# A change to a kernel

A Trainium2 kernel in Tile for eight cores. Each change is traced through the code before it is run; then its result is given, and at the end why.

## The inputs

From the reference program:

~~~python
D_MODEL = 1024
BATCH = 1
SEQ = 512
DEPTH = 2
CHUNK = 64
Q_BLOCK = 128
EPS = 1e-6
D_PLE = 256
D_FF = 2816
A_HEADS = 8
A_KV_HEADS = 2
A_HEAD_DIM = 64
A_WINDOW = 128
A_WINDOW_CHUNKS = A_WINDOW // CHUNK
S5_CH = 256
S5_GROUP = 16
S5_GROUPS = S5_CH // S5_GROUP
S5_STATE = 64
C_HEADS = 8
C_HEAD_DIM = 64
C_Q_RANK = 256
C_KV_RANK = 128
IDX_HEADS = 4
IDX_DIM = 64
TOPK_MAX = 256
D_HEADS = 4
D_HEAD_DIM = 64
EV_WIDTHS = (A_HEADS * A_HEAD_DIM, A_KV_HEADS * A_HEAD_DIM, A_KV_HEADS * A_HEAD_DIM, S5_CH)
EV_IN = A_HEADS * A_HEAD_DIM + 2 * A_KV_HEADS * A_HEAD_DIM + S5_CH
EV_OUT = A_HEADS * A_HEAD_DIM + S5_CH
OD_WIDTHS = (C_Q_RANK, C_KV_RANK, IDX_DIM, IDX_HEADS,
             2 * D_HEADS * D_HEAD_DIM, 2 * D_HEADS * D_HEAD_DIM, 2 * D_HEADS * D_HEAD_DIM)
OD_IN = C_Q_RANK + C_KV_RANK + IDX_DIM + IDX_HEADS + 6 * D_HEADS * D_HEAD_DIM
OD_OUT = C_HEADS * C_HEAD_DIM + 2 * D_HEADS * D_HEAD_DIM
kernel_name = 'hybrid_streaming_encoder'
~~~

The reference program's inputs, by name, type and shape, before any split over the cores:

~~~text
x: bfloat16 [1, 512, 1024]
p: bfloat16 [2, 1, 512, 256]
norms: bfloat16 [2, 4, 1024]
ffn_w_gate: bfloat16 [2, 2, 1024, 2816]
ffn_w_up: bfloat16 [2, 2, 1024, 2816]
ffn_w_down: bfloat16 [2, 2, 2816, 1024]
ple_w_gate: bfloat16 [2, 1024, 1024]
ple_w_proj: bfloat16 [2, 256, 1024]
ev_w_in: bfloat16 [1, 1024, 1024]
ev_w_out: bfloat16 [1, 768, 1024]
a_sinks: bfloat16 [1, 8]
s5_lam_re: bfloat16 [1, 16, 64]
s5_lam_im: bfloat16 [1, 16, 64]
s5_log_dt: bfloat16 [1, 16]
s5_b_re: bfloat16 [1, 16, 64, 16]
s5_b_im: bfloat16 [1, 16, 64, 16]
s5_c_re: bfloat16 [1, 16, 16, 64]
s5_c_im: bfloat16 [1, 16, 16, 64]
s5_d: bfloat16 [1, 16, 16]
s5_w_glu: bfloat16 [1, 256, 256]
od_w_in: bfloat16 [1, 1024, 1988]
od_w_out: bfloat16 [1, 1024, 1024]
c_q_norm: bfloat16 [1, 256]
c_kv_norm: bfloat16 [1, 128]
c_w_uq: bfloat16 [1, 256, 512]
c_w_uk: bfloat16 [1, 128, 8, 64]
c_w_uv: bfloat16 [1, 128, 8, 64]
c_w_qidx: bfloat16 [1, 256, 256]
d_lam_q1: bfloat16 [1, 64]
d_lam_k1: bfloat16 [1, 64]
d_lam_q2: bfloat16 [1, 64]
d_lam_k2: bfloat16 [1, 64]
d_head_norm: bfloat16 [1, 128]
final_norm: bfloat16 [1024]
~~~

## The kernel

This version passes the check below. Parts that the changes do not touch are left out, as marked.

~~~python
import math
from concourse import mybir
import concourse.bass as bass
from concourse.masks import make_identity
from concourse.kernels.custom_comms.mesh import tile_mesh_allgather_device, tile_mesh_alltoall_device
RG = [list(range(8))]
ALL = ("core_a", "core_b", "hbm")
BF = mybir.dt.bfloat16
F16 = mybir.dt.float16
F32 = mybir.dt.float32
I32 = mybir.dt.int32
AF = mybir.ActivationFunctionType
OP = mybir.AluOpType
AX = mybir.AxisListType
EPS = 1e-6
NEG = -1e30
LAM_INIT = 0.8 - 0.6 * math.exp(-0.3)
# ... lines 18 to 25 left out
def kernel(tc, ins, outs):
    nc = tc.nc
    out = outs[0]
    V, S, G, T = nc.vector, nc.scalar, nc.gpsimd, nc.tensor
# ... lines 30 to 32 left out
    with es:
        cpool = es.enter_context(tc.sbuf_pool(name="const", bufs=1))
        wpool = es.enter_context(tc.sbuf_pool(name="wts", bufs=1))
        work = es.enter_context(tc.sbuf_pool(name="work", bufs=1))
        psp = es.enter_context(tc.psum_pool(name="ps", bufs=1))
        def PS(tag="ms"):
            return psp.tile([128, 512], F32, name="ps_" + tag, tag=tag, bufs={"gu": 4, "dn": 2, "ms": 2}[tag])
        def mm(o, l, r, start, stop):
            return T.matmul(o, l, r, start=start, stop=stop)
        def W(shape, dt=F32, name="w", bufs=1, tag=None):
            return work.tile(shape, dt, name=name, tag=tag or name, bufs=bufs)
        W0 = W
        def C(shape, dt=F32, name="c"):
            return cpool.tile(shape, dt, name=name)
        xt = W([64, 1024], BF, "xt", tag="t2a")
        nc.sync.dma_start(out=xt[:], in_=ins["x"][0])
        DEPI = mybir.DependencyInfo(mybir.DependencyClass.Sync, mybir.DependencyReason.DATA)
        def load(dst, src, after=None):
            d = nc.sync.dma_start(out=dst, in_=src)
            if after is not None:
                tc.add_manual_dep(d.ins, after.ins.name, DEPI, reason="pace")
            return d
        def alloc_ffn():
            return (wpool.tile([128, 8, 352], BF, name="wg", bufs=2), wpool.tile([128, 8, 352], BF, name="wu", bufs=2),
                    wpool.tile([128, 3, 1024], BF, name="wd", bufs=2))
        def load_gu(n, w, after=None):
            i, s_ = n // 2, n % 2
            load(w[0][:], ins["ffn_w_gate"][i, s_].rearrange("(k p) f -> p k f", p=128), after)
            load(w[1][:], ins["ffn_w_up"][i, s_].rearrange("(k p) f -> p k f", p=128), after)
        def load_d(n, w, after=None):
            src = ins["ffn_w_down"][n // 2, n % 2]
            load(w[2][:, 0:2, :], src[0:256].rearrange("(k p) f -> p k f", p=128), after)
            load(w[2][0:96, 2, :], src[256:352], after)
        rowsA = W([9, 1024], BF, "rowsA", tag="t2b")
        load(rowsA[0:8, :], ins["norms"].rearrange("i n d -> (i n) d"))
        load(rowsA[8:9, :], ins["final_norm"][:].unsqueeze(0))
        ffw = {0: alloc_ffn()}
        load_gu(0, ffw[0])
        setup_pool = tc.sbuf_pool(name="setup", bufs=1)
        sp_ = setup_pool.__enter__()
        def WS(shape, dt=F32, name="w", bufs=1, tag=None):
            return sp_.tile(shape, dt, name=name, tag=tag or name, bufs=bufs)
        rowsB = WS([22, 128], BF, "rowsB")
        load(rowsB[0:8, :], ins["s5_lam_re"][0].rearrange("(j g) n -> j (g n)", g=2))
        load(rowsB[8:16, :], ins["s5_lam_im"][0].rearrange("(j g) n -> j (g n)", g=2))
        load(rowsB[16:18, :], ins["s5_d"][0].rearrange("(c g) p -> c (g p)", c=2))
        load(rowsB[18:20, :], ins["c_q_norm"][0].rearrange("(c p) -> c p", c=2))
        load(rowsB[20:21, :], ins["c_kv_norm"][:])
        load(rowsB[21:22, :], ins["d_head_norm"][:])
        ldt = WS([128, 8], BF, "ldt")
        sinkb = WS([128, 4], BF, "sinkb")
        ld = ins["s5_log_dt"][0].rearrange("(j g) -> g j", g=2)
        sk = ins["a_sinks"][0].rearrange("(g m) -> g m", g=2)
        for g2 in range(2):
            load(ldt[64 * g2:64 * g2 + 64, :], ld[g2:g2 + 1, :].broadcast_to([64, 8]))
        bnat = WS([128, 2, 8, 16], BF, "bnat")
        cnat = WS([128, 2, 2, 64], BF, "cnat")
        pt = WS([64, 2, 256], BF, "pt")
        lamv = WS([128, 4, 64], BF, "lamv")
# ... lines 92 to 98 stand in the diff
            load_d(0, ffw[0], after)
            for n, (b, c) in enumerate([("s5_b_re", "s5_c_re"), ("s5_b_im", "s5_c_im")]):
                load(bnat[:, n], ins[b][0].rearrange("(j g) n p -> (g n) j p", g=2), after)
                load(cnat[:, n], ins[c][0].rearrange("(c g) p n -> (g p) c n", c=2), after)
            for g2 in range(2):
                load(sinkb[64 * g2:64 * g2 + 64, :], sk[g2:g2 + 1, :].broadcast_to([64, 4]), after)
            load(pt[:], ins["p"][:, 0].rearrange("i t d -> t i d"), after)
            for i in range(2):
                load(wplp[i], ins["ple_w_proj"][i].rearrange("(k p) f -> p k f", p=128), after)
            evi = ins["ev_w_in"][0].rearrange("(k p) f -> p k f", p=128)
            load(wevin[:, :, 512:1024], evi[:, :, 512:1024], after)
            for n, nm in enumerate(["d_lam_q1", "d_lam_k1", "d_lam_q2", "d_lam_k2"]):
                load(lamv[:, n, :], ins[nm][:].broadcast_to([128, 64]), after)
        def loads_b(after):
            evi = ins["ev_w_in"][0].rearrange("(k p) f -> p k f", p=128)
            for g2 in range(2):
                for m in range(4):
                    load(wevin[:, :, 128 * m + 64 * g2:128 * m + 64 * g2 + 64],
                         evi[:, :, 256 * g2 + 64 * m:256 * g2 + 64 * m + 64], after)
            load(wglu[:], ins["s5_w_glu"][0].rearrange("(k p) f -> p k f", p=128), after)
            wo = ins["ev_w_out"][0]
            for g2 in range(2):
                load(wevout[64 * g2:64 * g2 + 64, 0:4, :], wo[256 * g2:256 * g2 + 256].rearrange("(m d) f -> d m f", d=64), after)
            load(wevout[:, 4:6, :], wo[512:768].rearrange("(c p) f -> p c f", p=128), after)
        idf = C([128, 128], F32, "idf")
        make_identity(nc, idf[:])
        idb = C([128, 128], BF, "idb")
        V.tensor_copy(idb[:], idf[:])
        idh = C([128, 128], F16, "idh")
        V.tensor_copy(idh[:], idf[:])
        onesf = C([128, 128], F32, "onesf")
        V.memset(onesf[:], 1.0)
        nhalf = C([128, 1], F32, "nhalf")
        V.memset(nhalf[:], -0.5)
        cinv = C([128, 3], F32, "cinv")
        invn = {}
        for n_, v_ in enumerate((1024, 256, 128)):
            V.memset(cinv[:, n_:n_ + 1], 1.0 / v_)
            invn[v_] = cinv[:, n_:n_ + 1]
        h = [W([128, 8, 32], F32, "h%d" % hf, bufs=2) for hf in range(2)]
        psx = PS()
        for k in range(8):
            mm(psx[:, 64 * k:64 * k + 64], xt[:, 128 * k:128 * k + 128], idb[0:64, 0:64], True, True)
        pv = psx[:].rearrange("p (k t) -> p k t", k=8)
        for hf in range(2):
            V.tensor_copy(h[hf][:], pv[:, :, 32 * hf:32 * hf + 32])
        gT = C([128, 8, 9], F32, "gT")
        psg = PS()
# ... lines 147 to 153 stand in the diff
            v = W([128, 1], F32, "v" + nm, bufs=2)
# ... lines 155 to 160 stand in the diff
            mm(ps2[:, 0:T_], onesf[0:T_, :], d[0:T_, 0:T_], True, True)
            return ps2[:, 0:T_]
        def norm_half(hf, gi, hi, lo, full=None):
            ht = h[hf]
            sq = W([128, 8, 32], F32, "sq%d" % hf)
            S.activation(sq[:], ht[:], AF.Square)
            hg = W([128, 8, 32], F32, "hg%d" % hf)
            V.tensor_mul(hg[:], ht[:], gT[:, :, gi:gi + 1].broadcast_to([128, 8, 32]))
            r = rstd_bc([sq[:, k, :] for k in range(8)], 1024, 32, "n%d" % hf)
            hn = full if full is not None else W([128, 8, 32], F32, "hn%d" % hf)
            V.tensor_mul(hn[:], hg[:], r.unsqueeze(1).broadcast_to([128, 8, 32]))
            if hi is not None:
                S.copy(hi, hn[:])
            if lo is not None:
                return V.tensor_sub(lo, hn[:], hi)
        last = [None]
        def ffn_front(hf, gi, nj):
            sn = W([128, nj, 8, 32], F16, "sn%d_%d" % (hf, nj), tag="sn%d" % hf)
            last[0] = norm_half(hf, gi, sn[:, 0], sn[:, 1] if nj == 2 else None)
            ev = W([128, 8, nj, 8, 32], F16, "ev%d_%d" % (hf, nj), tag="er%d" % hf)
            tile_mesh_allgather_device(tc, ev[:].rearrange("p r j k t -> p r (j k t)"), sn[:].rearrange("p j k t -> p (j k t)"),
                                       "R p f -> S p R f", replica_groups=RG, stream="h%d" % hf)
            return ev
        def ffn_mid(hf, ev, w, nj, hooks):
# ... lines 185 to 188 left out
            ah = W([128, 3, 2, 256], F16, "ah%d" % hf)
            for m in range(3):
                M = 128 if m < 2 else 96
                psg, psu = PS("gu"), PS("gu")
                for pt_, wt in ((psg, wg), (psu, wu)):
                    for k in range(8):
                        for j in range(nj):
                            mi_ = mm(pt_[0:M, 0:256], wt[:, k, 128 * m:128 * m + M], ev[:, :, j, k, :],
                                     k == 0 and j == 0, k == 7 and j == nj - 1)
                    if wt is wg:
                        at("g%d" % m, mi_)
                t = W([128, 256], F32, "ft", bufs=2)
                S.activation(t[0:M], psg[0:M, 0:256], AF.Tanh, scale=0.5)
                gs = W([128, 256], F32, "fgs", bufs=2)
                V.scalar_tensor_tensor(gs[0:M], t[0:M], 1.0, psg[0:M, 0:256], OP.add, OP.mult)
                if nj == 2:
                    a = W([128, 256], F32, "fa", bufs=2)
                    V.tensor_mul(a[0:M], gs[0:M], psu[0:M, 0:256])
                    S.copy(ah[0:M, m, 0, :], a[0:M])
# ... lines 208 to 213 left out
            for m2 in range(4):
# ... lines 215 to 226 left out
                if m2 % 2 == 0:
                    S.activation(dst, src, AF.Copy, scale=0.25)
                else:
                    V.tensor_scalar(dst, src, 0.25, None, OP.mult)
                at("d%d" % m2)
            pdt = F32 if nj == 2 else F16
            rc = W([128, 8, 256], pdt, "rc%d_%d" % (hf, nj), tag="er%d" % hf)
            tile_mesh_alltoall_device(tc, rc[:], part[:].rearrange("p s m t -> p s (m t)"), "R p S f -> S p R f",
                                      replica_groups=RG, stream="h%d" % hf)
            return rc
        def ffn_recv(hf, rc):
            red = W([128, 256], F32, "red%d" % hf, tag="sq%d" % hf)
            V.tensor_reduce(red[:], rc[:].rearrange("p r f -> p f r"), AX.X, OP.add)
            hn = W([128, 8, 32], F32, "h%d" % hf, bufs=2)
            V.tensor_add(hn[:], h[hf][:], red[:].rearrange("p (k t) -> p k t", k=8))
            h[hf] = hn
        c = {}
        rT = C([128, 22], F32, "rT")
        def setup_b1():
            pT = WS([128, 2, 2, 64], BF, "pT")
            ps = PS()
            for i in range(2):
                for k in range(2):
                    mm(ps[:, 128 * i + 64 * k:128 * i + 64 * k + 64], pt[:, i, 128 * k:128 * k + 128], idb[0:64, 0:64], True, True)
            V.tensor_copy(pT[:].rearrange("p i k t -> p (i k t)"), ps[:, 0:256])
            c["pp"] = []
            for i in range(2):
                ps = PS()
                for m in range(8):
                    for k in range(2):
                        mm(ps[:, 64 * m:64 * m + 64], wplp[i][:, k, 128 * m:128 * m + 128], pT[:, i, k, :], k == 0, k == 1)
                pp = C([128, 8, 64], F32, "pp%d" % i)
                S.activation(pp[:].rearrange("p k t -> p (k t)"), ps[:], AF.Copy, scale=0.5)
                c["pp"].append(pp)
            sinkT = C([128, 4], F32, "sinkT")
            V.tensor_copy(sinkT[:], sinkb[:])
            c["sink"] = sinkT
            lt = WS([128, 2, 64], F32, "lt")
            V.tensor_mul(lt[:], lamv[:, 0::2, :], lamv[:, 1::2, :])
            ls = WS([128, 2], F32, "ls")
            V.tensor_reduce(ls[:], lt[:], AX.X, OP.add)
            le = WS([128, 2], F32, "le")
            S.activation(le[:], ls[:], AF.Exp)
            lam = C([128, 1], F32, "lam")
            V.tensor_sub(lam[:], le[:, 0:1], le[:, 1:2])
            V.tensor_scalar(lam[:], lam[:], LAM_INIT, None, OP.add)
# ... lines 273 to 279 stand in the diff
            c["qbd"] = qbd
            for nm in ("qbd2", "dqbd"):
                q2 = C([128, 4, 128], F16, nm)
                G.memset(q2[:], 0.0)
                c[nm] = q2
            bigm = W([128, 1024], F32, "bigm", tag="part0")
            V.memset(bigm[:, 0:512], 0.0)
            V.memset(bigm[:, 512:1024], NEG)
            vm = C([128, 512], F32, "vm")
            V.tensor_copy(vm[:], bigm[:, bass.ds(448 - 64 * pid, 512)])
            pm8 = C([128, 8], F32, "pm8")
            V.memset(pm8[:], 0.0)
            V.memset(pm8[:, 0:1], NEG)
# ... lines 293 to 305 stand in the diff
            lrdt = WS([128, 8], F32, "lrdt")
            V.tensor_mul(lrdt[:], lr, dt[:])
            th = WS([128, 8], F32, "th")
            V.tensor_mul(th[:], li, dt[:])
            mag = WS([128, 8], F32, "mag")
            S.activation(mag[:], lrdt[:], AF.Exp)
            ti = WS([128, 78], I32, "ti")
            G.iota(ti[:, 0:64], [[1, 64]], base=0, channel_multiplier=0)
            G.iota(ti[:, 64:71], [[-64, 7]], base=448, channel_multiplier=0)
            G.iota(ti[:, 71:78], [[-64, 7]], base=385, channel_multiplier=0)
            tf = WS([128, 78], F32, "tf")
            V.tensor_copy(tf[:], ti[:])
            NT = 71
            an2 = W([128, 2, 8, NT], F32, "an2", tag="part0")
            ang = an2[:, 0]
            V.tensor_mul(ang[:], th[:].unsqueeze(2).broadcast_to([128, 8, NT]), tf[:, 0:NT].unsqueeze(1).broadcast_to([128, 8, NT]))
            nn = an2[:, 1]
            MAGIC = 12582912.0
            V.tensor_scalar(nn[:], ang[:], 1.0 / (2 * math.pi), None, OP.mult)
            V.tensor_scalar(nn[:], nn[:], MAGIC, None, OP.add)
            V.tensor_scalar(nn[:], nn[:], MAGIC, None, OP.subtract)
            V.scalar_tensor_tensor(ang[:], nn[:], -6.28125, ang[:], OP.mult, OP.add)
            V.scalar_tensor_tensor(ang[:], nn[:], -(2 * math.pi - 6.28125), ang[:], OP.mult, OP.add)
# ... lines 329 to 332 left out
            V.tensor_scalar(nn[:], ang[:], math.pi / 2, -2 * math.pi, OP.is_gt, OP.mult)
            V.scalar_tensor_tensor(nn[:], ang[:], math.pi / 2, nn[:], OP.add, OP.add)
            V.tensor_scalar(nn[:], nn[:], PI, -PI, OP.min, OP.max)
            mp = WS([128, 8, 7], F32, "mp")
            V.tensor_mul(mp[:], lrdt[:].unsqueeze(2).broadcast_to([128, 8, 7]), tf[:, 71:78].unsqueeze(1).broadcast_to([128, 8, 7]))
            S.activation(mp[:], mp[:], AF.Exp)
# ... lines 339 to 342 left out
            for nm, tb in (("pwr", ct), ("pwi", st)):
                full = WS([128, 8, 15], F32, nm + "f")
                V.memset(full[:], 0.0)
                V.tensor_mul(full[:, :, 0:7], mp[:], tb[:, :, 64:71])
                sl = C([128, 8, 8], F32, nm)
                V.tensor_copy(sl[:], full[:, :, bass.ds(7 - pid, 8)])
                pw.append(sl)
            c["pw"] = pw
            dec = early1[:, 1136:1648].rearrange("p (j t) -> p j t", j=8)
            V.tensor_copy(dec[:], mag[:].unsqueeze(2).broadcast_to([128, 8, 64]))
# ... lines 353 to 419 left out
        def hilo(hi, lo, src):
            S.copy(hi, src)
            V.tensor_sub(lo, src, hi)
# ... lines 423 to 425 left out
        def mixer0_(c, W):
            hnh = W([128, 2, 8, 64], F16, "hnh")
# ... lines 428 to 430 left out
            KJ = [(k, j) for k in range(8) for j in range(2)]
# ... lines 432 to 437 left out
            psk = PS("gu")
# ... lines 439 to 447 left out
            tile_mesh_allgather_device(tc, kva[:], kvp[:], "R p f -> S p R f", replica_groups=RG, stream="kv")
            psq = PS("gu")
# ... lines 450 to 453 left out
            qbd = c["qbd"]
            for g2 in range(2):
                pr = slice(64 * g2, 64 * g2 + 64)
# ... lines 457 to 480 left out
            tile_mesh_allgather_device(tc, ea[:], ends[:].rearrange("p a b -> p (a b)"), "R p f -> S p R f", replica_groups=RG, stream="s5")
# ... lines 482 to 494 left out
            mx = W([128, 4], F32, "mx0")
# ... lines 496 to 510 left out
            pT = W([64, 2, 512], F32, "pT0")
# ... lines 512 to 519 left out
            oc = W([128, 2, 6, 64], F16, "oc0")
            o4 = pso[:].rearrange("p (m g t) -> p m g t", m=4, g=2)
            for g2 in range(2):
                pr = slice(64 * g2, 64 * g2 + 64)
# ... lines 524 to 529 left out
            cs = W([128, 2, 8], F32, "cys")
# ... lines 531 to 533 left out
            V.tensor_reduce(cs[:, 0, :], c1[:], AX.X, OP.add)
# ... lines 535 to 537 left out
            V.tensor_reduce(cs[:, 1, :], c1[:], AX.X, OP.add)
            for n, (yy, rx) in enumerate(((yr, rr), (yi, ri))):
                V.tensor_add(yy[:, :, 0], yy[:, :, 0], cs[:, n, :])
                V.tensor_tensor_scan(fl(rx), fl(c["dec"]), fl(yy), 0.0, OP.mult, OP.add)
# ... lines 542 to 544 left out
            G.tensor_mul(a3[:], ct, ri[:])
            G.tensor_mul(a4[:], st, rr[:])
            G.tensor_add(a3[:], a3[:], a4[:])
            psy = PS("dn")
# ... lines 549 to 556 left out
            for cc in range(2):
                V.scalar_tensor_tensor(y[:, cc, :], uT[:, cc, :], rT[:, 16 + cc:17 + cc], psy[:, 64 * cc:64 * cc + 64], OP.mult, OP.add)
            y2 = W([128, 2, 64], F32, "s5y2")
            V.tensor_mul(y2[:], y[:], y[:])
            V.tensor_scalar(y2[:], y2[:], 0.044715, 1.0, OP.mult, OP.add)
            V.tensor_mul(y2[:], y2[:], y[:])
            S.activation(y2[:], y2[:], AF.Tanh, scale=math.sqrt(2 / math.pi))
            w2 = W([128, 2, 64], F32, "s5w2")
            V.scalar_tensor_tensor(w2[:], y2[:], 1.0, y[:], OP.add, OP.mult)
            wh = W([128, 2, 2, 64], F16, "s5wh")
            hilo(wh[:, 0], wh[:, 1], w2[:])
            psz = PS("dn")
            for m in range(2):
                n = 0
                for k in range(2):
                    for j in range(2):
                        mm(psz[:, 64 * m:64 * m + 64], wglu[:, k, 128 * m:128 * m + 128], wh[:, j, k, :], n == 0, n == 3)
                        n += 1
            t2 = W([128, 2, 64], F32, "s5t2")
            S.activation(t2[:].rearrange("p a b -> p (a b)"), psz[:, 0:128], AF.Tanh, scale=0.25)
            V.scalar_tensor_tensor(t2[:], t2[:], 1.0, w2[:], OP.add, OP.mult)
# ... lines 578 to 596 stand in the diff
            norm_half(hf, 4 * i + 3, sn[:, 0], sn[:, 1] if nj == 2 else None)
            ps = PS("ms")
            for m in range(8):
                n = 0
                for k in range(8):
                    for j in range(nj):
                        mm(ps[:, 32 * m:32 * m + 32], wpl[:, k, 128 * m:128 * m + 128], sn[:, j, k, :], n == 0, n == 8 * nj - 1)
                        n += 1
            t = W([128, 8, 32], F32, "plt%d" % hf, tag="hn%d" % hf)
            S.activation(t[:].rearrange("p k t -> p (k t)"), ps[:, 0:256], AF.Tanh, scale=0.5)
            V.scalar_tensor_tensor(t[:], t[:], 1.0, c["pp"][i][:, :, 32 * hf:32 * hf + 32], OP.add, OP.mult)
            hn = W([128, 8, 32], F32, "h%d" % hf, bufs=2)
            V.tensor_add(hn[:], h[hf][:], t[:])
            h[hf] = hn
# ... lines 611 to 687 stand in the diff
            S.copy(ql[:].rearrange("p a b -> p (a b)"), psl[:])
# ... lines 689 to 805 stand in the diff
            ffw[1] = alloc_ffn()
            loads_b(i)
            load_gu(1, ffw[1], i)
            load_d(1, ffw[1], i)
        rc = ffn_mid(0, ev[0], ffw[0], 2, {"g0": loads_a})
        setup_b1()
        setup_b2()
        rc = [rc, ffn_mid(1, ev[1], ffw[0], 2, {"g0": hook0b, "m0": lambda: ffn_recv(0, rc)})]
        ffn_recv(1, rc[1])
        setup_pool.__exit__(None, None, None)
        mixer0(c)
        M1 = {}
        def hook1a(i):
            M1["wpl0"] = wpool.tile([128, 8, 1024], BF, name="wpl", bufs=1)
            load(M1["wpl0"][:], ins["ple_w_gate"][0].rearrange("(k p) f -> p k f", p=128), i)
        def hook1b(i):
            ffw[2] = alloc_ffn()
# ... lines 823 to 830 stand in the diff
        ev = [ffn_front(hf, 2, 2) for hf in range(2)]
        R = {}
        R[0] = ffn_mid(0, ev[0], ffw[1], 2, {"g0": hook1a, "g1": load_od1})
        def ple0(hf):
            ple(hf, 0, M1["wpl0"], c, 2)
            ev[hf] = ffn_front(hf, 4, 2)
        R[1] = ffn_mid(1, ev[1], ffw[1], 2, {"g1": hook1b, "g2": load_od2, "m0": lambda: ffn_recv(0, R[0]), "m2": lambda: ple0(0)})
        wuq = C([128, 2, 512], BF, "wuq")
        wqi = C([128, 2, 256], BF, "wqi")
        wuk = C([128, 512], BF, "wuk")
        wuv = C([128, 512], BF, "wuv")
        def hook2a(i):
            load(wuk[:], ins["c_w_uk"][0].rearrange("r h d -> r (h d)"), i)
            load(wuq[:], ins["c_w_uq"][0].rearrange("(k p) f -> p k f", p=128), i)
            load(wqi[:], ins["c_w_qidx"][0].rearrange("(k p) f -> p k f", p=128), i)
            load(wuv[:], ins["c_w_uv"][0].rearrange("r h d -> r (h d)"), i)
            ffw[3] = alloc_ffn()
            load_gu(3, ffw[3], i)
            load_d(3, ffw[3], i)
        def hook2b(i):
            M1["wodout"] = wpool.tile([128, 8, 1024], BF, name="wodout", tag="wout")
            load(M1["wodout"][:], ins["od_w_out"][0].rearrange("(k p) f -> p k f", p=128), i)
            M1["wpl1"] = wpool.tile([128, 8, 1024], BF, name="wpl", bufs=1)
            load(M1["wpl1"][:], ins["ple_w_gate"][1].rearrange("(k p) f -> p k f", p=128), i)
        R[0] = ffn_mid(0, ev[0], ffw[2], 2, {"m0": lambda: ffn_recv(1, R[1]), "m2": lambda: ple0(1), "g1": hook2a})
        R[1] = ffn_mid(1, ev[1], ffw[2], 2, {"g1": hook2b, "m0": lambda: ffn_recv(0, R[0])})
        ffn_recv(1, R[1])
        psk = PS("ms")
        for m in range(4):
# ... lines 860 to 866 stand in the diff
        oT = W([64, 1024], BF, "oT", tag="t2a")
        fj = W([128, 8, 64], F32, "fj", tag="t2b")
        def tail(hf):
            ple(hf, 1, M1["wpl1"], c, 1)
            norm_half(hf, 8, None, None, full=fj[:, :, 32 * hf:32 * hf + 32])
        tail(0)
        ffn_recv(1, R[1])
        tail(1)
        for b in range(2):
            ps = PS("gu")
            for k in range(4):
                mm(ps[0:64, 128 * k:128 * k + 128], fj[:, 4 * b + k, :], idf[:], True, True)
            S.copy(oT[:, 512 * b:512 * b + 512], ps[0:64, :])
        oall = wpool.tile([64, 8, 1024], BF, name="oall", tag="win")
        tile_mesh_allgather_device(tc, oall[:], oT[:], "R p f -> S p R f", replica_groups=RG, stream="kv")
        nc.sync.dma_start(out=out[0].rearrange("(r p) f -> p r f", p=64), in_=oall[:])
~~~

## The check

Each version is built for the chip and then run in the instruction-level simulator with its race detector on. The run must end, and the outputs must be finite and agree with the reference within bounds. A version can fail by a data race, a semaphore race, a deadlock, NaN or inf, wrong values, a read of memory that it has not written, or a refusal by the build. The simulator fills memory that was never written with NaN and refuses most reads of bytes that still belong to an earlier tile. Tile gives a tile its slot at its first write; tiles of one tag take their slots in the order in which the code first writes them, while other ready work may be reordered; a deadlock over slots is found when the kernel is built.

## Change 1, to the kernel above

~~~diff
--- before.py
+++ after.py
@@ -92,7 +92,7 @@
         early2 = wpool.tile([128, 8192], BF, name="early2", tag="win2")
         wplp = [early2[:, 2048 * i:2048 * i + 2048].rearrange("p (k f) -> p k f", k=2) for i in range(2)]
         early1 = wpool.tile([128, 4096], F32, name="early1", tag="wpl")
-        wevin = wpool.tile([128, 8, 1024], BF, name="wevin", tag="win")
+        wevin = wpool.tile([128, 8, 1028], BF, name="wevin", tag="win")
         wglu = C([128, 2, 256], BF, "wglu")
         wevout = wpool.tile([128, 6, 1024], BF, name="wevout", tag="wout")
         def loads_a(after):
@@ -147,7 +147,7 @@
         for k in range(8):
             mm(psg[:, 9 * k:9 * k + 9], rowsA[:, 128 * k:128 * k + 128], idb[0:9, 0:9], True, True)
         V.tensor_copy(gT[:].rearrange("p k n -> p (k n)"), psg[:, 0:72])
-        def rstd_bc(lhs_list, n, T_, nm):
+        def rstd_bc(lhs_list, n, T_, nm, keep=None):
             ps = PS()
             for a, l in enumerate(lhs_list):
                 mm(ps[0:T_, 0:1], l, invn[n], a == 0, a == len(lhs_list) - 1)
@@ -155,6 +155,8 @@
             V.tensor_scalar(v[0:T_], ps[0:T_, 0:1], EPS, None, OP.add)
             r = W([128, 1], F32, "r" + nm, bufs=2)
             G.tensor_tensor(r[0:T_], v[0:T_], nhalf[0:T_], OP.pow)
+            if keep is not None:
+                keep.append(r)
             d = W([128, 128], F32, "rd" + nm, bufs=1)
             G.tensor_scalar(d[0:T_, 0:T_], idf[0:T_, 0:T_], r[0:T_, 0:1], None, OP.mult)
             ps2 = PS()
@@ -273,7 +275,10 @@
             sg = C([128, 1], F32, "sg")
             V.memset(sg[0:64], 1.0)
             V.tensor_scalar(sg[64:128], lam[64:128], -1.0, None, OP.mult)
-            c["sg"] = sg
+            idst = C([128, 64], F32, "idst")
+            V.tensor_scalar(idst[0:64, :], idf[0:64, 0:64], sg[0:64, 0:1], None, OP.mult)
+            V.tensor_scalar(idst[64:128, :], idf[64:128, 64:128], sg[64:128, 0:1], None, OP.mult)
+            c["idst"] = idst
         def setup_a():
             qbd = C([128, 4, 128], F32, "qbd")
             G.memset(qbd[:], 0.0)
@@ -293,13 +298,18 @@
             pm = C([128, 1], F32, "pm")
             V.tensor_copy(pm[:], pm8[:, bass.ds(pid, 1)])
             c["vm"], c["pm"] = vm, pm
-            idst = C([128, 64], F32, "idst")
-            V.tensor_copy(idst[0:64, :], idf[0:64, 0:64])
-            V.tensor_copy(idst[64:128, :], idf[64:128, 64:128])
-            c["idst"] = idst
+            vmb = C([128, 512], BF, "vmb")
+            V.tensor_copy(vmb[:], vm[:])
+            sel2 = C([64, 128], F32, "sel2")
+            V.tensor_copy(sel2[:, 0:64], idf[0:64, 0:64])
+            V.tensor_copy(sel2[:, 64:128], idf[0:64, 0:64])
+            c["vmb"], c["sel2"] = vmb, sel2
             psr = PS()
             mm(psr[:, 0:22], rowsB[:], idb[0:22, 0:22], True, True)
             V.tensor_copy(rT[:], psr[:, 0:22])
+            hn2 = C([128, 1], F32, "hn2")
+            V.tensor_scalar(hn2[:], rT[:, 21:22], 1.0 - LAM_INIT, None, OP.mult)
+            c["hn2"] = hn2
             lr, li = rT[:, 0:8], rT[:, 8:16]
             dt = WS([128, 8], F32, "dt")
             S.activation(dt[:], ldt[:], AF.Exp)
@@ -578,19 +588,25 @@
             ob = W([128, 2, 64], F32, "s5ob")
             V.tensor_scalar(ob[:], t2[:], 0.25, None, OP.mult)
             hilo(oc[:, 0, 4:6, :], oc[:, 1, 4:6, :], ob[:])
-            out_proj(oc, wevout, 6, 2)
-        def out_proj(oc, w, nk, nj):
+            out_proj(oc, wevout, range(6), 2)
+        def out_proj(oc, w, ks, nj, eng=None):
             ps = PS("dn")
+            nk = len(ks)
             for m in range(8):
                 n = 0
-                for k in range(nk):
+                for k in ks:
                     for j in range(nj):
                         mm(ps[:, 64 * m:64 * m + 64], w[:, k, 128 * m:128 * m + 128], oc[:, j, k, :], n == 0, n == nk * nj - 1)
                         n += 1
             pv = ps[:].rearrange("p (k t) -> p k t", k=8)
             for hf in range(2):
                 hn = W([128, 8, 32], F32, "h%d" % hf, bufs=2)
-                V.tensor_add(hn[:], h[hf][:], pv[:, :, 32 * hf:32 * hf + 32])
+                if eng is None:
+                    V.tensor_add(hn[:], h[hf][:], pv[:, :, 32 * hf:32 * hf + 32])
+                else:
+                    dl = W([128, 8, 32], F32, "dl%d" % hf, tag="hg%d" % hf)
+                    S.copy(dl[:], pv[:, :, 32 * hf:32 * hf + 32])
+                    eng.tensor_add(hn[:], h[hf][:], dl[:])
                 h[hf] = hn
         def ple(hf, i, wpl, c, nj):
             sn = W([128, 2, 8, 32], F16, "psn%d" % hf, tag="sn%d" % hf)
@@ -611,77 +627,111 @@
         def mixer1(*a):
             with tc.sbuf_pool(name="mx1", bufs=1) as mp_:
                 mixer1_(*a, lambda shape, dt=F32, name="w", bufs=1, tag=None: mp_.tile(shape, dt, name=name, tag=tag or name, bufs=bufs))
-        def mixer1_(c, wod, wod2, wodout, wuq, wuk, wuv, wqi, wukT, W):
+        def mixer1_(c, wod, wod2, wodout, wuq, wuv, wqi2, wukT, W):
             hnh = W0([128, 2, 8, 64], F16, "hnh1", tag="t2a")
             for hf in range(2):
                 sl = slice(32 * hf, 32 * hf + 32)
                 norm_half(hf, 5, hnh[:, 0, :, sl], hnh[:, 1, :, sl])
             KJ = [(k, j) for k in range(8) for j in range(2)]
-            psc = PS("gu")
+            vmb = c["vmb"]
+            psk = PS("gu")
             for n, (k, j) in enumerate(KJ):
-                mm(psc[:, 0:64], wod[:, k, 256:384], hnh[:, j, k, :], n == 0, n == 15)
-            for n, (k, j) in enumerate(KJ):
-                mm(psc[0:64, 64:128], wod[:, k, 384:448], hnh[:, j, k, :], n == 0, n == 15)
-            ckv = W([128, 64], F32, "ckv")
-            S.copy(ckv[:], psc[:, 0:64])
-            X1 = W([128, 96], F32, "X1")
-            G.memset(X1[64:128, 32:96], 0.0)
-            S.copy(X1[0:64, 32:96], psc[0:64, 64:128])
-            sqk = W([128, 64], F32, "sqk")
-            V.tensor_mul(sqk[:], ckv[:], ckv[:])
-            r = rstd_bc([sqk[:]], 128, 64, "ck")
-            V.scalar_tensor_tensor(X1[:, 0:32].bitcast(F16), ckv[:], rT[:, 20:21], r, OP.mult, OP.mult)
-            A1 = W([128, 8, 96], F32, "A1")
-            A1c = A1[:, :, 0:32].bitcast(F16)
-            tile_mesh_allgather_device(tc, A1[:], X1[:], "R p f -> S p R f", replica_groups=RG, stream="kv")
+                mm(psk[:, 0:64], wod[:, k, 384:512], hnh[:, j, k, :], n == 0, n == 15)
+            X0 = W([128, 64], F16, "X0")
+            S.copy(X0[:], psk[:, 0:64])
+            V.tensor_sub(X0[64:128], psk[64:128, 0:64], X0[64:128])
+            A0 = W([128, 8, 64], F16, "A0")
+            tile_mesh_allgather_device(tc, A0[:], X0[:], "R p f -> S p R f", replica_groups=RG, stream="kv")
             psq = PS("gu")
             for m in range(2):
                 for n, (k, j) in enumerate(KJ):
                     mm(psq[:, 64 * m:64 * m + 64], wod[:, k, 128 * m:128 * m + 128], hnh[:, j, k, :], n == 0, n == 15)
-            for n, (k, j) in enumerate(KJ):
-                for d2 in range(1):
-                    mm(psq[0:64, 128:132], hnh[:, j, k, :], wod[:, k, 448:452], n == 0, n == 15)
-            cq = W([128, 2, 64], F32, "cq")
-            S.copy(cq[:].rearrange("p a b -> p (a b)"), psq[:, 0:128])
-            widx = W([64, 4], F32, "widx")
-            V.tensor_scalar(widx[:], psq[0:64, 128:132], 1.0 / 16, None, OP.mult)
+            cqh = W([128, 2, 2, 64], F16, "cqh")
+            for k in range(2):
+                V.tensor_scalar(cqh[:, 0, k, :], psq[:, 64 * k:64 * k + 64], rT[:, 18 + k:19 + k], None, OP.mult)
+                V.scalar_tensor_tensor(cqh[:, 1, k, :], psq[:, 64 * k:64 * k + 64], rT[:, 18 + k:19 + k], cqh[:, 0, k, :], OP.mult, OP.subtract)
             sqq = W([128, 2, 64], F32, "sqq")
-            V.tensor_mul(sqq[:], cq[:], cq[:])
-            r = rstd_bc([sqq[:, 0, :], sqq[:, 1, :]], 256, 64, "ck")
-            cqn = W([128, 2, 64], F32, "cqn")
-            for k in range(2):
-                V.scalar_tensor_tensor(cqn[:, k, :], cq[:, k, :], rT[:, 18 + k:19 + k], r, OP.mult, OP.mult)
-            cqh = W([128, 2, 2, 64], F16, "cqh")
-            hilo(cqh[:, 0], cqh[:, 1], cqn[:])
+            S.activation(sqq[:].rearrange("p a b -> p (a b)"), psq[:, 0:128], AF.Square)
             psi = PS("gu")
             for hh in range(4):
                 n = 0
                 for k in range(2):
                     for j in range(2):
-                        mm(psi[0:64, 64 * hh:64 * hh + 64], wqi[:, k, 64 * hh:64 * hh + 64], cqh[:, j, k, :], n == 0, n == 3)
+                        mm(psi[:, 64 * hh:64 * hh + 64], wqi2[:, k, hh, :], cqh[:, j, k, :], n == 0, n == 3)
                         n += 1
-            qi = W0([64, 4, 2, 64], F32, "qi", tag="t2b")
-            for dd in range(2):
-                S.copy(qi[:, :, dd, :], psi[0:64, 0:256].rearrange("p (h t) -> p h t", h=4))
-            sel2 = W([64, 128], F32, "sel2")
-            V.tensor_copy(sel2[:, 0:64], idf[0:64, 0:64])
-            V.tensor_copy(sel2[:, 64:128], idf[0:64, 0:64])
-            psw = PS("ms")
-            mm(psw[:, 0:4], sel2[:], widx[:], True, True)
+            qhi = W([128, 4, 2, 64], F16, "qhi")
+            qlo = W([64, 4, 2, 64], F16, "qlo")
+            pv_ = psi[:, 0:256].rearrange("p (h t) -> p h t", h=4)
+            S.copy(qhi[:, :, 0, :], pv_)
+            V.tensor_copy(qhi[:, :, 1, :], pv_)
+            V.tensor_sub(qlo[:, :, 0, :], pv_[0:64], qhi[0:64, :, 0, :])
+            V.tensor_sub(qlo[:, :, 1, :], pv_[0:64], qhi[0:64, :, 1, :])
+            psw = PS("gu")
+            for n, (k, j) in enumerate(KJ):
+                mm(psw[0:64, 0:4], hnh[:, j, k, :], wod[:, k, 512:516], n == 0, n == 15)
+            rtok = []
+            r = rstd_bc([sqq[:, 0, :], sqq[:, 1, :]], 256, 64, "ck", rtok)
+            widx = W([64, 4], F32, "widx")
+            V.tensor_scalar(widx[:], psw[0:64, 0:4], rtok[0][0:64, 0:1], 1.0 / 16, OP.mult, OP.mult)
+            rq = W([128, 64], F32, "rq")
+            S.copy(rq[:], r)
+            psw2 = PS("ms")
+            mm(psw2[:, 0:4], c["sel2"][:], widx[:], True, True)
             w128 = W([128, 4], F32, "w128")
-            V.tensor_copy(w128[:], psw[:, 0:4])
-            psq2 = PS("gu")
+            V.tensor_copy(w128[:], psw2[:, 0:4])
+            s_er0 = W0([128, 4, 512], F32, "s_er0", tag="er0")
+            s_er1 = W0([128, 4, 512], F32, "s_er1", tag="er1")
+            isc = s_er0[:, 0]
+            for hh in range(4):
+                ps = PS("gu")
+                mm(ps[:], qhi[:, hh].rearrange("p a b -> p (a b)"), A0[:], True, False)
+                mm(ps[:], qlo[:, hh].rearrange("p a b -> p (a b)"), A0[0:64], False, True)
+                rl = s_er0[:, 2 + hh % 2]
+                S.activation(rl[:], ps[:], AF.Relu)
+                V.scalar_tensor_tensor(isc[:], rl[:], w128[:, hh:hh + 1], c["vm"][:] if hh == 0 else isc[:], OP.mult, OP.add)
+            psc = PS("dn")
+            for n, (k, j) in enumerate(KJ):
+                mm(psc[:, 0:64], wod[:, k, 256:384], hnh[:, j, k, :], n == 0, n == 15)
+            ckv = W([128, 64], F32, "ckv")
+            S.copy(ckv[:], psc[:, 0:64])
+            sqk = W([128, 64], F32, "sqk")
+            G.tensor_mul(sqk[:], ckv[:], ckv[:])
+            r = rstd_bc([sqk[:]], 128, 64, "ck")
+            X1 = W([128, 64], F16, "X1")
+            V.scalar_tensor_tensor(X1[:], ckv[:], rT[:, 20:21], r, OP.mult, OP.mult)
+            A1 = W([128, 8, 64], F16, "A1")
+            tile_mesh_allgather_device(tc, A1[:], X1[:], "R p f -> S p R f", replica_groups=RG, stream="kv")
+            psd = PS("dn")
+            for m in range(4):
+                for k in range(8):
+                    mm(psd[:, 64 * m:64 * m + 64], wod2[:, k, 128 * m:128 * m + 128], hnh[:, 0, k, :], k == 0, k == 7)
+            X2 = W([128, 256], F16, "X2")
+            S.copy(X2[:], psd[:, 0:256])
+            A2v = W0([64, 8, 512], F16, "A2v", tag="part0")
+            slot1 = W0([128, 2048], F32, "slot1", tag="part1")
+            A2k = slot1[:, 0:1024].bitcast(F16).rearrange("p (r f) -> p r f", r=8)
+            lgs = [slot1[:, 1024 + 512 * i:1536 + 512 * i] for i in range(2)]
+            tile_mesh_allgather_device(tc, A2k, X2[:], "R p f -> S p R f", replica_groups=RG, stream="s5")
+            psv = PS("dn")
+            for k in range(8):
+                mm(psv[0:64, :], hnh[:, 0, k, :], wod2[:, k, 512:1024], k == 0, k == 7)
+            X3 = W([64, 512], F16, "X3")
+            S.copy(X3[:], psv[0:64, :])
+            tile_mesh_allgather_device(tc, A2v[:], X3[:], "R p f -> S p R f", replica_groups=RG, stream="s5")
+            psq2 = PS("dn")
             for m in range(4):
                 n = 0
                 for k in range(2):
                     for j in range(2):
                         mm(psq2[:, 64 * m:64 * m + 64], wuq[:, k, 128 * m:128 * m + 128], cqh[:, j, k, :], n == 0, n == 3)
                         n += 1
+            qraw = W([128, 4, 64], F32, "qraw")
+            S.activation(qraw[:].rearrange("p a b -> p (a b)"), psq2[:, 0:256], AF.Copy, scale=0.125)
             qbd = c["qbd2"]
             for g2 in range(2):
                 pr = slice(64 * g2, 64 * g2 + 64)
-                S.copy(qbd[pr, :, 64 * g2:64 * g2 + 64], psq2[pr, 0:256].rearrange("p (m t) -> p m t", m=4))
-            psl = PS("gu")
+                G.tensor_mul(qbd[pr, :, 64 * g2:64 * g2 + 64], qraw[pr], rq[pr].unsqueeze(1).broadcast_to([64, 4, 64]))
+            psl = PS("dn")
             for m in range(4):
                 mm(psl[:, 128 * m:128 * m + 128], wukT[:, m, :], qbd[:, m, :], True, True)
             ql = W([128, 4, 128], F16, "ql")
@@ -689,117 +739,98 @@
             psd = PS("dn")
             for m in range(4):
                 for k in range(8):
-                    mm(psd[:, 64 * m:64 * m + 64], wod2[:, k, 128 * m:128 * m + 128], hnh[:, 0, k, :], k == 0, k == 7)
-            X2 = W([128, 768], F16, "X2")
-            G.memset(X2[64:128, 256:768], 0.0)
-            S.copy(X2[:, 0:256], psd[:, 0:256])
-            psv = PS("dn")
-            for k in range(8):
-                mm(psv[0:64, :], hnh[:, 0, k, :], wod2[:, k, 512:1024], k == 0, k == 7)
-            S.copy(X2[0:64, 256:768], psv[0:64, :])
-            A2v = W0([128, 8, 512], F16, "A2v", tag="part0")
-            slot1 = W0([128, 2048], F32, "slot1", tag="part1")
-            A2k = slot1[:, 0:1024].bitcast(F16).rearrange("p (r f) -> p r f", r=8)
-            lgs = [slot1[:, 1024 + 512 * i:1536 + 512 * i] for i in range(2)]
-            tile_mesh_allgather_device(tc, A2k, X2[:, 0:256], "R p f -> S p R f", replica_groups=RG, stream="s5")
-            tile_mesh_allgather_device(tc, A2v[:], X2[:, 256:768], "R p f -> S p R f", replica_groups=RG, stream="s5")
-            psd = PS("dn")
-            for m in range(4):
-                for k in range(8):
-                    mm(psd[:, 64 * m:64 * m + 64], wod[:, k, 452 + 128 * m:580 + 128 * m], hnh[:, 0, k, :], k == 0, k == 7)
+                    mm(psd[:, 64 * m:64 * m + 64], wod[:, k, 516 + 128 * m:644 + 128 * m], hnh[:, 0, k, :], k == 0, k == 7)
             dqbd = c["dqbd"]
             for g2 in range(2):
                 pr = slice(64 * g2, 64 * g2 + 64)
                 S.activation(dqbd[pr, :, 64 * g2:64 * g2 + 64], psd[pr, 0:256].rearrange("p (m t) -> p m t", m=4), AF.Copy, scale=0.125)
-            kid = A1[0:64, :, 32:96]
-            s_er0 = W0([128, 4, 512], F32, "s_er0", tag="er0")
-            s_er1 = W0([128, 4, 512], F32, "s_er1", tag="er1")
-            isc = s_er0[:, 0]
-            for hh in range(4):
-                ps = PS("gu")
-                mm(ps[:], qi[:, hh].rearrange("p a b -> p (a b)"), kid, True, True)
-                rl = s_er0[:, 2 + hh % 2]
-                S.activation(rl[:], ps[:], AF.Relu)
-                V.scalar_tensor_tensor(isc[:], rl[:], w128[:, hh:hh + 1], c["vm"][:] if hh == 0 else isc[:], OP.mult, OP.add)
             REP = -3e38
-            t8 = W([128, 8], F32, "t8", bufs=2)
             for rnd in range(16):
                 t8 = W([128, 8], F32, "t8", bufs=2)
                 V.max(t8[:], isc[:])
                 V.match_replace(isc[:], t8[:], isc[:], REP)
-            sm = s_er0[:, 1]
-            V.tensor_scalar(sm[:], isc[:], -2e38, NEG, OP.is_gt, OP.mult)
-            V.tensor_tensor(sm[:], sm[:], c["vm"][:], OP.min)
+            smb = W([128, 512], BF, "smb")
+            V.tensor_scalar(smb[:], isc[:], -2e38, NEG, OP.is_gt, OP.mult)
+            psL = []
+            for m in range(4):
+                ps = PS("gu")
+                mm(ps[:], ql[:, m, :], A1[:], True, False)
+                mm(ps[:], idb[:], vmb[:], False, False)
+                psL.append(ps)
             ckT = W([128, 4, 128], F16, "ckT")
-            pst = PS("gu")
-            cka = W([128, 8, 64], F16, "cka")
-            V.tensor_copy(cka[:], A1c)
+            pst = PS("dn")
             for b in range(4):
-                mm(pst[:, 128 * b:128 * b + 128], cka[:, 2 * b:2 * b + 2, :].rearrange("p a b -> p (a b)"), idh[:], True, True)
+                mm(pst[:, 128 * b:128 * b + 128], A1[:, 2 * b:2 * b + 2, :].rearrange("p a b -> p (a b)"), idh[:], True, True)
             S.copy(ckT[:].rearrange("p a b -> p (a b)"), pst[:])
-            def softmax_tiles(m, ps, mask, nm):
-                lg = lgs[m % 2]
-                V.tensor_tensor(lg[:], ps[:], mask[:], OP.add)
-                mx = W([128, 1], F32, nm + "mx", bufs=2)
-                V.tensor_reduce(mx[:], lg[:], AX.X, OP.max)
-                V.tensor_scalar(mx[:], mx[:], -1.0, None, OP.mult)
+            oc = W([128, 1, 8, 64], F16, "oc1")
+            od = W([128, 4, 64], F32, "od")
+            for hh in range(4):
+                ps = PS("dn")
+                mm(ps[:], dqbd[:, hh, :], A2k[:, :, 64 * hh:64 * hh + 64], True, False)
+                mm(ps[:], idb[:], vmb[:], False, True)
+                lg = lgs[hh % 2]
+                S.copy(lg[:], ps[:])
+                m1 = W([128, 256], F32, "dm1", bufs=1)
+                G.tensor_tensor(m1[:], lg[:, 0:256], lg[:, 256:512], OP.max)
+                G.tensor_tensor(m1[:, 0:128], m1[:, 0:128], m1[:, 128:256], OP.max)
+                mx = W([128, 1], F32, "dmx", bufs=2)
+                V.tensor_reduce(mx[:], m1[:, 0:128], AX.X, OP.max, negate=True)
                 e = W([128, 512], F16, "sme", bufs=2)
-                sm_ = W([128, 1], F32, nm + "s", bufs=2)
+                sm_ = W([128, 1], F32, "ds", bufs=2)
                 S.activation(e[:], lg[:], AF.Exp, bias=mx[:, 0:1], accum_out=sm_[:])
-                rs = W([128, 1], F32, nm + "r", bufs=2)
+                rs = W([128, 1], F32, "dr", bufs=2)
                 V.reciprocal(rs[:], sm_[:])
-                return e, rs
-            oc = W([128, 1, 8, 64], F16, "oc1")
-            psO = PS("dn")
-            for hh in range(4):
-                ps = PS("gu")
-                mm(ps[:], dqbd[:, hh, :], A2k[:, :, 64 * hh:64 * hh + 64], True, True)
-                e, rs = softmax_tiles(hh, ps, c["vm"], "d")
-                V.tensor_mul(rs[:], rs[:], c["sg"][:])
                 D = W([128, 64], F16, "dD", bufs=2)
-                V.tensor_scalar(D[:], c["idst"][:], rs[:, 0:1], None, OP.mult)
-                pa = PS("gu")
+                G.tensor_scalar(D[:], c["idst"][:], rs[:, 0:1], None, OP.mult)
+                pa = PS("ms")
                 for r_ in range(8):
                     mm(pa[0:64, 64 * r_:64 * r_ + 64], e[:, 64 * r_:64 * r_ + 64], D[:], True, True)
                 aT = W([64, 8, 64], F16, "daT", bufs=2)
                 S.copy(aT[:].rearrange("p a b -> p (a b)"), pa[0:64, :])
+                psO = PS("ms")
                 for r_ in range(8):
-                    mm(psO[:, 64 * hh:64 * hh + 64], A2v[0:64, r_, 128 * hh:128 + 128 * hh], aT[:, r_, :], r_ == 0, r_ == 7)
-            od = W([128, 256], F32, "od")
-            S.copy(od[:], psO[:, 0:256])
+                    mm(psO[:, 0:64], A2v[:, r_, 128 * hh:128 + 128 * hh], aT[:, r_, :], r_ == 0, r_ == 7)
+                S.copy(od[:, hh, :], psO[:, 0:64])
             sqo = W([128, 256], F32, "sqo")
-            G.tensor_mul(sqo[:], od[:], od[:])
-            hn2 = W([128, 1], F32, "hn2")
-            V.tensor_scalar(hn2[:], rT[:, 21:22], 1.0 - LAM_INIT, None, OP.mult)
+            odf = od[:].rearrange("p a b -> p (a b)")
+            G.tensor_mul(sqo[:], odf, odf)
+            hn2 = c["hn2"]
             for b in range(2):
                 r = rstd_bc([sqo[:, 128 * b:128 * b + 128]], 128, 128, "ck")
-                V.scalar_tensor_tensor(oc[:, 0, 4 + 2 * b:6 + 2 * b, :].rearrange("p a b -> p (a b)"), od[:, 128 * b:128 * b + 128], hn2[:, 0:1], r, OP.mult, OP.mult)
+                rs_ = W([128, 128], F32, "rs_", bufs=2)
+                S.copy(rs_[:], r)
+                G.tensor_mul(rs_[:], rs_[:], odf[:, 128 * b:128 * b + 128])
+                G.tensor_scalar(oc[:, 0, 4 + 2 * b:6 + 2 * b, :].rearrange("p a b -> p (a b)"), rs_[:], hn2[:, 0:1], None, OP.mult)
+            out_proj(oc, wodout, range(4, 8), 1, G)
             psC = PS("dn")
             pT = s_er1[:, 2:4].rearrange("p a b -> p (a b)").bitcast(F16).rearrange("p (b m q) -> p b m q", b=4, m=4)
             for m in range(4):
-                ps = PS("gu")
-                mm(ps[:], ql[:, m, :], A1c, True, True)
-                pl = s_er1[:, m % 2]
-                S.activation(pl[:], ps[:], AF.Copy, scale=0.125)
-                e, rs = softmax_tiles(m, pl, sm, "c")
+                mm(psL[m][:], idb[:], smb[:], False, True)
+                mx = W([128, 1], F32, "cmx", bufs=2)
+                V.tensor_reduce(mx[:], psL[m][:], AX.X, OP.max, negate=True)
+                e = W([128, 512], F16, "cme", bufs=2)
+                sm_ = W([128, 1], F32, "cs", bufs=2)
+                S.activation(e[:], psL[m][:], AF.Exp, bias=mx[:, 0:1], accum_out=sm_[:])
+                rs = W([128, 1], F32, "cr", bufs=2)
+                V.reciprocal(rs[:], sm_[:])
                 D = W([128, 128], F16, "cD", bufs=2)
-                G.tensor_scalar(D[:], idf[:], rs[:, 0:1], None, OP.mult)
-                pa = PS("gu")
+                V.tensor_scalar(D[:], idf[:], rs[:, 0:1], None, OP.mult)
+                pa = PS("ms")
                 for b in range(4):
                     mm(pa[:, 128 * b:128 * b + 128], e[:, 128 * b:128 * b + 128], D[:], True, True)
-                S.copy(pT[:, :, m, :], pa[:].rearrange("p (b q) -> p b q", b=4))
+                (S.copy if m % 2 else V.tensor_copy)(pT[:, :, m, :], pa[:].rearrange("p (b q) -> p b q", b=4))
             for b in range(4):
                 mm(psC[:], ckT[:, b, :], pT[:, b].rearrange("p m q -> p (m q)"), b == 0, b == 3)
             cx = W([128, 4, 128], F16, "cx")
-            S.copy(cx[:].rearrange("p a b -> p (a b)"), psC[:])
+            S.copy(cx[:, 0:2].rearrange("p a b -> p (a b)"), psC[:, 0:256])
+            V.tensor_copy(cx[:, 2:4].rearrange("p a b -> p (a b)"), psC[:, 256:512])
             psV = PS("gu")
             for m in range(4):
                 mm(psV[:, 128 * m:128 * m + 128], wuv[:, 128 * m:128 * m + 128], cx[:, m, :], True, True)
             v4 = psV[:].rearrange("p (m g t) -> p m g t", m=4, g=2)
-            for g2 in range(2):
-                pr = slice(64 * g2, 64 * g2 + 64)
-                V.tensor_copy(oc[pr, 0, 0:4, :], v4[pr, :, g2, :])
-            out_proj(oc, wodout, 8, 1)
+            V.tensor_copy(oc[0:64, 0, 0:4, :], v4[0:64, :, 0, :])
+            S.copy(oc[64:128, 0, 0:4, :], v4[64:128, :, 1, :])
+            out_proj(oc, wodout, range(0, 4), 1)
         ev = [ffn_front(hf, 0, 2) for hf in range(2)]
         setup_a()
         def hook0b(i):
@@ -823,8 +854,10 @@
             load_gu(2, ffw[2], i)
             load_d(2, ffw[2], i)
         def load_od1(i):
-            M1["wod"] = wpool.tile([128, 8, 964], BF, name="wod", tag="win")
-            load(M1["wod"][:], ins["od_w_in"][0].rearrange("(k p) f -> p k f", p=128)[:, :, 0:964], i)
+            M1["wod"] = wpool.tile([128, 8, 1028], BF, name="wod", tag="win")
+            odi = ins["od_w_in"][0].rearrange("(k p) f -> p k f", p=128)
+            load(M1["wod"][:, :, 0:448], odi[:, :, 0:448], i)
+            load(M1["wod"][:, :, 448:1028], odi[:, :, 384:964], i)
         def load_od2(i):
             M1["wod2"] = wpool.tile([128, 8, 1024], BF, name="wod2", tag="win2")
             load(M1["wod2"][:], ins["od_w_in"][0].rearrange("(k p) f -> p k f", p=128)[:, :, 964:1988], i)
@@ -860,7 +893,11 @@
             mm(psk[:, 128 * m:128 * m + 128], wuk[:, 128 * m:128 * m + 128], idb[:], True, True)
         wukT = C([128, 4, 128], F16, "wukT")
         S.copy(wukT[:].rearrange("p a b -> p (a b)"), psk[:])
-        mixer1(c, M1["wod"], M1["wod2"], M1["wodout"], wuq, wuk, wuv, wqi, wukT)
+        wqi2 = C([128, 2, 4, 128], BF, "wqi2")
+        wq4 = wqi[:].rearrange("p k (h d) -> p k h d", h=4)
+        for d2 in range(2):
+            G.tensor_copy(wqi2[:, :, :, 64 * d2:64 * d2 + 64], wq4)
+        mixer1(c, M1["wod"], M1["wod2"], M1["wodout"], wuq, wuv, wqi2, wukT)
         ev = [ffn_front(hf, 6, 1) for hf in range(2)]
         R[0] = ffn_mid(0, ev[0], ffw[3], 1, {})
         R[1] = ffn_mid(1, ev[1], ffw[3], 1, {"m0": lambda: ffn_recv(0, R[0])})
~~~

### Trace

1. The hunks in order.
- `wevin` grows to [128, 8, 1028] (tag `win`).
- `rstd_bc` gains `keep`.
- `idst` moves to `setup_b1` and absorbs `sg`.
- `setup_a` adds `vmb`, `sel2`, `hn2`.
- `out_proj` takes a k range and an engine; `dl` uses tags `hg0`/`hg1`.
- `mixer1_` is reordered: new gather `A0` on stream `kv`, fp16 hi/lo indexer, q norm applied late, masks added by matmul, `psL` held in four `gu` banks, projection split in two.
- `load_od1` makes a 1028-column `wod` with two loads.
- The call adds `wqi2`.

2. Do the `wod` columns line up? `[:, :, 0:448]` takes source 0:448; `448:1028` takes source 384:964, 580 columns each. So `384:512` is the index key twice (384:448, 384:448). `512:516` is source 448:452, the four index weights. The query slice at m=0 is `516:644`, source 452:580; at m=3 it is `900:1028`, source 836:964. The last column is in range and written. In `wevin`, loads fill 0:1024. The printed users of the old tile had width 1024, so the four extra columns are new; lines 432 to 453 are left out. The maps agree.

3. Are `idst`, `hn2`, `sel2` and `vmb` written first? `setup_a` and `setup_b1` both run before `mixer1`. `sg` is written in both halves before each half of `idst` is scaled, operands sharing partitions 0:64 and then 64:128. `rT` is written before `hn2`. `D` is now `idst*rs`, so rows 64:128 carry `-lam/sum` as before. `c["sg"]` loses its only printed reader.

4. Is the hi/lo indexer right? `S.copy(X0[:], psk[:, 0:64])` fills 128 partitions; `V.tensor_sub(X0[64:128], ...)` replaces the upper half by the residual. `wqi2` holds each head's 64 columns twice, both written by `G.tensor_copy`, so psi rows 64:128 repeat rows 0:64. For hh=0, 1 and 3 the first matmul gives qhi·khi + qhi·klo over 128 rows and the second adds qlo·khi over 64. The missing qlo·klo is about 2^-22 relative. Start flags are `True, False` and `False, True`, on one bank with no other group. A0[:] has 8·64 = 512 columns, one bank.

5. Does late normalisation change the ranking? `cqh` holds q times its weight without r. r is positive, and `widx` is multiplied by `rtok[0][0:64, 0:1]`, the per-token scalar with tokens on partitions 0:64; relu commutes with it. `rtok[0]` is the first `rck` buffer of two, and the next `rstd_bc` comes later. For attention, `rq` copies the broadcast r, and `qbd2` gets `qraw*rq` with 0.125 already applied; the later 0.125 copy is gone, so the scale occurs once. Both `cqh` instructions read one PSUM tensor and at most SBUF besides.

6. Can `ms` recycle `r` too early? `rstd_bc` uses two `ms` tiles; `psw2` then takes the older. `S.copy(rq[:], r)` is written before `psw2`. In the tail, `rs_` copies r before the next `rstd_bc`. For each D head, `pa` and `psO` alternate in the two slots, each drained by an S copy. No circular wait appears.

7. Does holding four `gu` banks block progress? `psL` 0 to 3 take all four. Until their release, `pst`, the D scores, out_proj and `psC` use `dn`, and `pa`, `psO` and the norms use `ms`. `psV` is the next `gu` request, after every `psL` has been read by Exp. PE meets `mm(psL[m][:], idb[:], smb[:], False, True)` after the D heads; it waits for `smb`, which depends on V's sixteen rounds and not on that matmul. `dn` sequence: pst, four D tiles, out_proj, psC, out_proj; the out_proj tile is read by S before its slot returns. This closes.

8. Are the accumulated banks sound? Each `psL` starts over all 512 columns, then vmb and smb add without start. The Trainium skill's PSUM page says `first_mm` clears the whole bank over written quadrants; no second start enters a held bank. The middle group stays open while PE works in other banks, which is permitted.

9. Can mask values overflow? `vmb` and `smb` are 0 or about -1e30; both together give -2e30, finite in fp32. The identity matmul sums 0·(-1e30) = -0, no NaN. Selected entries are -3e38, so `is_gt -2e38` is 0 and they remain, as min did before. Each row has an unmasked own chunk (columns below 64+64·pid), though selection among masked ties follows the same rounds. Exp uses `negate=True` maxima, so the argument stays at or below zero.

10. Is the D maximum complete? `m1` folds 0:256 with 256:512, then 0:128 with 128:256; the reduce covers 128. G's inputs `lg`, `m1`, `idst`, `rs_`, `odf`, `dl` and `h` are all SBUF; none is PSUM, which GpSimd cannot reach. `negate=True` is an argument whose legality the printed lines do not settle.

11. Does the split projection miss a chunk or race on `h`? `range(4,8)` reads oc 4:8, all written by b=0 (4:6) and b=1 (6:8); `range(0,4)` reads 0:4 after V and S fill partitions 0:64 and 64:128. nk is 4, so n ends at 3 = stop. With two `h` buffers, the second sum reuses the first slot only after G's add has read it. `dl` has the shape of `hg`.

12. Gathers: `A0` and `A1` run in turn on `kv`; `A2k` and `A2v` on `s5`, as two did before. `A2v` is [64, 8, 512] from `X3` [64, 512], fully written by `S.copy`; `oall` uses the same 64-partition form. X1 and X2 are fully written, so the removed memsets leave no gap. The helper's internals are not printed.

13. Space: const grows by 1024 + 512 + 2048 bytes and a little more, `win` by 64. The mx1 pool goes from about 20.1 KB to 24.9 KB: smb, m1, rs_, cme and qhi/qlo outweigh smaller A1 and X2 and removed cka. The total cannot be formed from printed lines.

14. No fault follows from the traced lines. The riskiest new access is the long-held `psL` accumulation, closed by whole-bank tiles and by `dn`/`ms` serving everything between. Remaining doubt is total space and two gathers on `kv`. The forecast is a pass.

Verdict before the run: it passes the check (chance of passing: 77 in 100).

### Result

The version was refused by the build.

~~~text
AssertionError: tensor_tensor on nc.gpsimd: max with in0 dt.float32, in1 dt.float32 and out dt.float32 has no Pool-engine datapath: with a floating-point out the Pool engine runs only pow, or add, subtract and mult on floating-point inputs (neuron-cc: NCC_IBIR766 "the Pool engine only supports pow/add/subtract/mult for float TensorTensor", or NCC_IXCG966 / NCC_IXCG083 when in0 is a 32- or 64-bit integer); use nc.vector.tensor_tensor
~~~

## Trying a fix

The build refuses a `tensor_tensor` on `nc.gpsimd` whose op is `max` with dt.float32 inputs and output: with a floating-point output the Pool engine has only pow, add, subtract and mult. The change brings in two such lines, `G.tensor_tensor(m1[:], lg[:, 0:256], lg[:, 256:512], OP.max)` and the fold of `m1[:, 0:128]` with `m1[:, 128:256]`; `lg` and `m1` are both F32, and the first of them sets off the message. Step 10 asked only where Pool's operands lie. A repair must take the maximum of all 512 columns off Pool. `V.tensor_reduce` already follows, so it can read `lg[:]` whole, and `m1` goes. Moving both folds to V would also do, with more instructions. The other printed float Pool operations that combine values are pow, mult and add.

~~~diff
--- before.py
+++ after.py
@@ -771,9 +771,6 @@
                 lg = lgs[hh % 2]
                 S.copy(lg[:], ps[:])
-                m1 = W([128, 256], F32, "dm1", bufs=1)
-                G.tensor_tensor(m1[:], lg[:, 0:256], lg[:, 256:512], OP.max)
-                G.tensor_tensor(m1[:, 0:128], m1[:, 0:128], m1[:, 128:256], OP.max)
                 mx = W([128, 1], F32, "dmx", bufs=2)
-                V.tensor_reduce(mx[:], m1[:, 0:128], AX.X, OP.max, negate=True)
+                V.tensor_reduce(mx[:], lg[:], AX.X, OP.max, negate=True)
                 e = W([128, 512], F16, "sme", bufs=2)
                 sm_ = W([128, 1], F32, "ds", bufs=2)
~~~

No float maximum is left on Pool in the printed lines, and one reduce over 512 columns gives the same maximum as the two folds and the reduce over 128. Dropping `m1` frees 1024 bytes per partition, so the patch adds no space. The refusal came before the rest of the build: `negate=True`, the space total and the four held `gu` banks are still untested. The traced order of slots closes, so a pass is more likely. Chance of passing: 77 in 100.

The patched version passed the check.

The pass bears out that the Pool maxima were what the build refused, and that one reduce over `lg[:]` serves; the patched version was not run on a chip. This cures the fault for the check. It gives up the Pool share of the maximum: VectorE now reduces 512 columns per head where the change left it 128. Keeping both folds on VectorE would also remove the refused lines, but no run tested that.

## Why change 1 failed

The rule that decides is a pair, operation and dtype, on GpSimd, and it comes from the build's own message: a two-tensor operation legal there as a float product or sum is not thereby legal as a maximum. Before the change these lines were protected because `softmax_tiles` took the whole row maximum on VectorE, with `V.tensor_reduce(mx[:], lg[:], AX.X, OP.max)`, and gave GpSimd no part of it.

On a chip. The build refuses this version, so no program exists and nothing reaches a chip.

The trace in hindsight. Step 10 went wrong. It described the fold and then tested the Pool instructions only for memory: "none is PSUM, which GpSimd cannot reach". Whether the engine has the operation for that dtype was never asked, though the op and the F32 tiles stood in the diff. Step 14's "No fault follows from the traced lines" was therefore false.

The kernel before the change gave a hint. In its printed lines the two-tensor work on GpSimd is `OP.pow`, `tensor_mul` and `tensor_add`, while every printed maximum over a row runs on VectorE. That is a warning and not a proof; the rule itself has to be taken from the message.

The doubt in step 10 about `negate=True` fell on a harmless argument: the patched version keeps it and passes. Step 13's doubt about space is settled only for the patched version, which fits without the 1024 bytes per partition of `m1`. Step 14 named the held `psL` banks as the riskiest access, and the patched version keeps those as well.

To carry over. When a change moves elementwise work to GpSimd, check the ALU operation together with the dtypes, not only whether the operands are in SBUF: a `tensor_tensor` there with a floating-point output may be pow, or add, subtract or mult on floating-point inputs, and nothing else, so not max.
